# A change to a kernel

A Trainium2 kernel in raw Bass. Each change is traced through the code before it is run; then its result is given, and at the end why.

## The inputs

From the reference program:

~~~python
D_MODEL = 2048
BATCH = 1
SEQ = 512
DEPTH = 1
D_HEAD = 64
N_ATTN_HEADS = D_MODEL // 256
D_VALUE = 2 * D_HEAD
ATTN_WIDTH = N_ATTN_HEADS * D_VALUE
CONV_WIDTH = D_MODEL // 2
CONV_SIZE = 3
Q_BLOCK = 128
ROPE_THETA = 10000.0
NORM_EPS = 1e-5
DEEPNORM_ALPHA = (2.0 * DEPTH) ** 0.25
DEEPNORM_BETA = (8.0 * DEPTH) ** -0.25
SEG_WIDTHS = (ATTN_WIDTH, ATTN_WIDTH, ATTN_WIDTH, ATTN_WIDTH,
              CONV_WIDTH, CONV_WIDTH, CONV_WIDTH, CONV_WIDTH,
              D_MODEL, D_MODEL)
IN_WIDTH = sum(SEG_WIDTHS)
SEG_SPLITS = tuple(int(v) for v in np.cumsum(SEG_WIDTHS)[:-1])
kernel_name = "hybrid_diffattn_shortconv_gated_deepnorm"
_drawn_inputs = setup_inputs
def setup_inputs(seed: int = 0) -> dict:
    key = jax.random.key(seed)
    ks = jax.random.split(key, 20)
    f32 = jnp.float32
    L, D = DEPTH, D_MODEL
    nrm = lambda k, shape: jax.random.normal(k, shape, f32)
    x = nrm(ks[0], (BATCH, SEQ, D))
    c = nrm(ks[1], (BATCH, D))
    positions = jnp.broadcast_to(jnp.arange(SEQ, dtype=jnp.int32), (BATCH, SEQ))
    w_mod = nrm(ks[2], (L, D, 3 * D)) * (0.2 * D ** -0.5)
    b_mod = nrm(ks[3], (L, 3 * D)) * 0.02
    col_scale = jnp.concatenate([
        jnp.full((w,), DEEPNORM_BETA if i in (2, 6) else 1.0, f32)
        for i, w in enumerate(SEG_WIDTHS)])
    w_in = nrm(ks[4], (L, D, IN_WIDTH)) * (D ** -0.5) * col_scale
    lq1 = nrm(ks[5], (L, D_HEAD)) * 0.1
    lk1 = nrm(ks[6], (L, D_HEAD)) * 0.1
    lq2 = nrm(ks[7], (L, D_HEAD)) * 0.1
    lk2 = nrm(ks[8], (L, D_HEAD)) * 0.1
    subln_gain = 1.0 + 0.02 * nrm(ks[9], (L, D_VALUE))
    conv_w = nrm(ks[10], (L, CONV_SIZE, CONV_WIDTH)) * (CONV_SIZE ** -0.5)
    w_proj_a = nrm(ks[11], (L, ATTN_WIDTH, D)) * (DEEPNORM_BETA * ATTN_WIDTH ** -0.5)
    w_proj_b = nrm(ks[12], (L, CONV_WIDTH, D)) * (DEEPNORM_BETA * CONV_WIDTH ** -0.5)
    w_out = nrm(ks[13], (L, D, D)) * (DEEPNORM_BETA * D ** -0.5)
    ln_gain = 1.0 + 0.02 * nrm(ks[14], (L, D))
    ln_bias = 0.02 * nrm(ks[15], (L, D))
    return {"x": x, "c": c, "positions": positions, "w_mod": w_mod, "b_mod": b_mod,
            "w_in": w_in, "lambda_q1": lq1, "lambda_k1": lk1, "lambda_q2": lq2,
            "lambda_k2": lk2, "subln_gain": subln_gain, "conv_w": conv_w,
            "w_proj_a": w_proj_a, "w_proj_b": w_proj_b, "w_out": w_out,
            "ln_gain": ln_gain, "ln_bias": ln_bias}
def setup_inputs(seed=0):
    import zlib
    import numpy as np
    out = dict(_drawn_inputs(seed))
    spreads = {}
    factors = {'b_mod': 8.0,
     'lambda_q1': 200.0,
     'lambda_k1': 8.0,
     'lambda_q2': 8.0,
     'lambda_k2': 8.0,
     'subln_gain': 111.29,
     'conv_w': 4.026,
     'w_proj_a': 3.367,
     'w_proj_b': 4.109,
     'ln_gain': 21.425,
     'ln_bias': 21.331}
    for name, (base, spread) in spreads.items():
        noise = np.random.default_rng([zlib.crc32(name.encode()), seed]).standard_normal(out[name].shape)
        drawn = base * np.exp(spread * noise) if base else spread * noise
        out[name] = __import__('jax').numpy.asarray(drawn.astype(out[name].dtype))
    for name, factor in factors.items():
        out[name] = (out[name] * factor).astype(out[name].dtype)
    return out
~~~

## The kernel

This version passes the check below. Parts that the changes do not touch are left out, as marked.

~~~python
from contextlib import ExitStack
import numpy as np
import concourse.bass as bass
from concourse import mybir
F32 = mybir.dt.float32
F32R = mybir.dt.float32r
I32 = mybir.dt.int32
ALU = mybir.AluOpType
ACT = mybir.ActivationFunctionType
AX = mybir.AxisListType
P = 128
D = 2048
T = 512
KT = D // P
HEADS = 8
DH = 64
SEG = 1024
NT = T // P
COLS = 512
GATE_A, GATE_B = 8 * SEG, 8 * SEG + D
EPS = 1e-5
ALPHA = 2.0 ** 0.25
LAMBDA_INIT = 0.8 - 0.6
BIG = 3.0e38
RAW_START = 4
BASE = 1
GROUPS = 8
G_COLS = 2 * P
MOD_CHUNKS = 4
MOD_STEPS = 4
SCALE_SLOTS = 8
SHIFT_SLOTS = 4
SHIFTS = D // COLS
SCALE_STEPS = GROUPS * MOD_CHUNKS * MOD_STEPS
V_COLS = (896, 896, 1024, 1600)
V_FIRST = tuple(c * 5 // 8 for c in V_COLS)
LEAD = 3
SLOTS = 4
HC_HALVES, HC_BLOCKS = 16, 2
MERGE_HALVES, MERGE_BLOCKS = 12, 2
OUT_HALVES, OUT_BLOCKS = 8, 1
MERGES = D // COLS
G2 = GROUPS * 2 + 2
Q0 = G2 + 8
HEAD0 = Q0 + 8
FIRST_BLOCKS = 2
G_TILES = 3
SPILLED = 12
ENDS = SPILLED // 4
A0, A_BLOCK0 = HEAD0 + HEADS * HC_HALVES - HC_HALVES // 2, FIRST_BLOCKS + HEADS * HC_BLOCKS
A_END0 = A0 + MERGE_HALVES
A_END_BLOCK = A_BLOCK0 + MERGE_BLOCKS
B0, B_BLOCK0 = A_END0 + 4 * ENDS, A_END_BLOCK + ENDS
BIAS_PIECES = 6
SHIFT_BEFORE = (G2 + 2, G2 + 5, Q0 + 1, Q0 + 5)
O0, O_BLOCK0 = B0 + MERGES * MERGE_HALVES, B_BLOCK0 + MERGES * MERGE_BLOCKS
HALVES = O0 + (D // COLS) * OUT_HALVES
PHASE_TILES = ((3, 2), (1, 0))
SCORE_AT = {(0, 3): (0, 0), (0, 2): (1, 0), (1, 3): (2, 0), (1, 2): (3, 0),
            (0, 1): (0, 0), (0, 0): (0, 256), (1, 1): (1, 0), (1, 0): (1, 256)}
TURNED_AT = {3: (0, 0), 2: (1, 0), 0: (1, 384), 1: (2, 0)}
PROB_AT = {3: 0, 2: 512, 0: 896, 1: 1024}
PACKED = 1280
C_IDENT, C_MASK, C_FREQ, C_SIGN, C_WIDTH = 0, 128, 256, 257, 258
def constants():
    c = np.zeros((P, C_WIDTH), np.float32)
    c[:, C_IDENT:C_IDENT + P] = np.eye(P)
    q, k = np.meshgrid(np.arange(P), np.arange(P), indexing="ij")
    c[:, C_MASK:C_MASK + P] = np.where(k <= q, BIG, -BIG)
    freq = (10000.0 ** (-np.arange(0, DH, 2) / DH)).astype(np.float32)
    c[:, C_FREQ] = np.tile(freq, 4)
    c[:, C_SIGN] = np.where((np.arange(P) // 32) % 2 == 0, -1.0, 1.0)
    return c
def decoder_block(nc, x, xT, cT, positions, w_mod, b_mod, b_cols, w_in, lams, gain, conv_w, w_tail,
                  ln_gain, ln_bias, consts, out):
    ctx = ExitStack()
    with ctx:
        def sb(name, shape, dt=F32, scope=None):
            return (scope or ctx).enter_context(nc.sbuf_tensor(name, shape, dt))
        def sem(name):
            return ctx.enter_context(nc.semaphore(name))
# ... lines 82 to 86 left out
        gain_col, eps_col, one_col = cols3[:, 0:1], cols3[:, 1:2], cols3[:, 2:3]
# ... lines 88 to 99 left out
        raw = sb("raw", [P, 2, 4, COLS])
# ... lines 101 to 106 left out
        sin = sb("sin", [P, T])
        def stage(name_shapes):
            scope = ExitStack()
            made = [sb(n, s, d, scope) for n, s, d in name_shapes]
            scope.close()
            return made
        with ExitStack() as place:
            mod_sum = sb("mod_sum", [P, 2, 2, COLS], F32, place)
# ... lines 115 to 121 left out
        x_in, w_mod_in, lam_in = stage([("x_in", [P, KT, T], F32),
                                        ("w_mod_in", [P, SHIFT_SLOTS * MOD_STEPS * COLS], F32),
                                        ("lam_in", [P, 4, DH], F32)])
# ... lines 125 to 141 left out
        acc = ctx.enter_context(nc.psum_tensor("acc", [P, 4, COLS], F32))
        sc = ctx.enter_context(nc.psum_tensor("sc", [P, 3, 512], F32))
        misc = ctx.enter_context(nc.psum_tensor("misc", [P, 512], F32))
        g_raw = nc.dram_tensor("g_raw", (SPILLED * P, T), F32, kind="Internal").ap().rearrange(
            "(n p) t -> p n t", p=P)
        def scale_in(c):
            at = (c % SCALE_SLOTS) * MOD_STEPS * G_COLS
            return w_mod_in[:, at:at + MOD_STEPS * G_COLS].rearrange("p (k c) -> p k c", k=MOD_STEPS)
        def shift_in(d):
            at = (d % SHIFT_SLOTS) * MOD_STEPS * COLS
            return w_mod_in[:, at:at + MOD_STEPS * COLS].rearrange("p (k c) -> p k c", k=MOD_STEPS)
        def scores(m, t, first, last):
            b, c0 = SCORE_AT[m, t]
            return misc[:, c0 + first:c0 + last] if b == 3 else sc[:, b, c0 + first:c0 + last]
        ident = cst[:, C_IDENT:C_IDENT + P]
        mask = cst[:, C_MASK:C_MASK + P]
        b_in = sem("b_in")
        small_in = sem("small_in")
        ones_set = sem("ones_set")
        c_in = sem("c_in")
        x_landed = [sem("x_landed0"), sem("x_landed1")]
        bias_in = sem("bias_in")
        sums_clear = sem("sums_clear")
        scale_landed = [sem(f"scale_landed{s}") for s in range(SCALE_SLOTS)]
        shift_landed = [sem(f"shift_landed{s}") for s in range(SHIFT_SLOTS)]
        mod_step = sem("mod_step")
        shift_ready = sem("shift_ready")
        u2_full = sem("u2_full")
# ... lines 170 to 185 left out
        raw_landed = [sem("raw_landed0"), sem("raw_landed1")]
# ... lines 187 to 226 left out
        SMALL = 5
        block = ctx.enter_context(nc.Block())
        @block.gpsimd
        def _(pool):
            def store(n, first, tiles, source):
                pool.dma_start(g_raw[:, first:first + tiles, :], source).then_inc(g_stored[n], 16)
            for n in range(4):
                pool.wait_ge(bank_drained[n], 1 + BASE)
# ... lines 235 to 242 left out
            def gate_piece(i, m):
                pool.wait_ge(gate_free, i * 4 + (m + 1))
                pool.dma_start(gate_in[:, :],
                               w_mod[bass.ds(i * (2 * P) + (m // 2) * P, P),
                                     2 * D + (m % 2) * (D // 2):2 * D + (m % 2 + 1) * (D // 2)]
                               ).then_inc(gate_landed, 16)
            def bias_piece(i, j):
                pool.wait_ge(bias_free, i * BIAS_PIECES + (j + 3))
                pool.dma_start(bias_w[:, :],
                               w_in[bass.ds(i * (2 * P) + (j // 3) * P, P),
                                    GATE_A + (j % 3) * COLS:GATE_A + (j % 3 + 1) * COLS]
                               ).then_inc(bias_landed, 16)
# ... lines 255 to 273 left out
        def _(sp):
            sp.dma_start(c_col[:, :], cT).then_inc(c_in, 16)
            sp.dma_start(b_col[:, :], b_cols).then_inc(b_in, 16)
            def wait_raw(i, per, u):
                sp.wait_ge(lo_ready, i * (2 * per) + (2 * (u - 1) + RAW_START))
            def head_unit(s, col, raw_slot):
                rows = w_in[s * 4 * P:(s + 1) * 4 * P, 0:4 * SEG]
                quarter(rows, col, raw_slot)
            def conv_unit(s, col, raw_slot):
                rows = w_in[s * 4 * P:(s + 1) * 4 * P, 4 * SEG:8 * SEG]
                quarter(rows, col, raw_slot)
            def quarter(rows, col, raw_slot, tiles=4):
                view = rows.rearrange("(k p) (g c) -> p k g c", p=P, g=4)
                for k in range(tiles):
                    sp.dma_start(raw[:, raw_slot, k, :].rearrange("p (g c) -> p g c", g=4),
                                 view[:, k, :, bass.ds(col, P)]).then_inc(raw_landed[raw_slot], 16)
            def scale_chunk(c):
                g, n = divmod(c, MOD_CHUNKS)
                if c >= SCALE_SLOTS:
                    sp.wait_ge(mod_step, MOD_STEPS * (c - SCALE_SLOTS + 1))
                rows = w_mod[n * MOD_STEPS * P:(n + 1) * MOD_STEPS * P, D + g * G_COLS:D + (g + 1) * G_COLS]
                sp.dma_start(scale_in(c), rows.rearrange("(k p) c -> p k c", p=P)
                             ).then_inc(scale_landed[c % SCALE_SLOTS], 16)
            def shift_chunk(d):
                j, n = divmod(d, MOD_CHUNKS)
                if d < SHIFT_SLOTS:
                    sp.wait_ge(mod_step, SCALE_STEPS - MOD_STEPS * (SCALE_SLOTS - 2 * d - 2))
                else:
                    sp.wait_ge(mod_step, SCALE_STEPS + MOD_STEPS * (d - SHIFT_SLOTS + 1))
                rows = w_mod[n * MOD_STEPS * P:(n + 1) * MOD_STEPS * P, j * COLS:(j + 1) * COLS]
                sp.dma_start(shift_in(d), rows.rearrange("(k p) c -> p k c", p=P)
                             ).then_inc(shift_landed[d % SHIFT_SLOTS], 16)
            def plain_unit(w, r, col, i, per, unit):
                wait_raw(i, per, unit)
                sp.dma_start(raw[:, unit % 2], w[r * 4 * P:(r + 1) * 4 * P, bass.ds(col, COLS)].rearrange(
                    "(k p) c -> p k c", p=P)).then_inc(raw_landed[unit % 2], 64)
            for g in range(GROUPS):
                for n in range(MOD_CHUNKS):
                    scale_chunk(g * MOD_CHUNKS + n)
                    if n == 1:
                        sp.dma_start(x_in[:, 2 * g:2 * g + 2, :],
                                     xT[g * 2 * P:(g + 1) * 2 * P, :].rearrange("(k p) t -> p k t", p=P)
                                     ).then_inc(x_landed[g % 2], 16)
                    if n == 2:
                        if g >= 2:
                            wait_raw(0, 0, g)
                        rows = w_in[g * 2 * P:(g + 1) * 2 * P, GATE_A:GATE_A + (4 + G_TILES) * P].rearrange(
                            "(k p) c -> p k c", p=P)
                        sp.dma_start(raw[:, g % 2, 0:2, :], rows[:, :, 0:COLS]).then_inc(raw_landed[g % 2], 32)
                        sp.dma_start(raw[:, g % 2, 2:4, 0:G_TILES * P], rows[:, :, COLS:COLS + G_TILES * P]
                                     ).then_inc(raw_landed[g % 2], 32)
            wait_raw(0, 0, GROUPS)
            sp.dma_start(raw[:, 0, :, :].rearrange("p a (b c) -> p (a b) c", c=P),
                         w_in[:, GATE_A + (4 + G_TILES) * P:GATE_A + (5 + G_TILES) * P].rearrange(
                             "(k p) c -> p k c", p=P)).then_inc(raw_landed[0], 64)
            shift_chunk(0)
            shift_chunk(1)
            def gate_unit(r):
                plain_unit(w_in, r, GATE_A + 2 * COLS, 0, 0, G2 // 2 + r)
            def first_unit(r):
                wait_raw(0, 0, Q0 // 2 + r)
                head_unit(r, 0, (Q0 // 2 + r) % 2)
            gate_unit(0)
            shift_chunk(2)
            shift_chunk(3)
            sp.dma_start(cst[:, :], consts).then_inc(small_in, 16)
            sp.dma_start(sin[:, :].bitcast(I32), positions.broadcast_to([P, T])).then_inc(small_in, 16)
            sp.dma_start(conv_col[:, :], conv_w).then_inc(small_in, 16)
            sp.dma_start(gain_col[:, :], gain).then_inc(small_in, 16)
            sp.dma_start(lam_in[:, :, :].rearrange("p a d -> p (a d)"),
                         lams.broadcast_to([P, 4 * DH])).then_inc(small_in, 16)
            gate_unit(1)
            shift_chunk(4)
            gate_unit(2)
            for d in (5, 6, 7):
                shift_chunk(d)
            gate_unit(3)
            for d in (8, 9, 10):
                shift_chunk(d)
            first_unit(0)
            shift_chunk(11)
            shift_chunk(12)
            first_unit(1)
            shift_chunk(13)
            shift_chunk(14)
            first_unit(2)
            shift_chunk(15)
            first_unit(3)
            with sp.Fori(0, HEADS - 1) as i:
                for s in range(8):
                    unit = HEAD0 // 2 + s
                    wait_raw(i, 8, unit)
                    if s < 4:
# ... lines 367 to 388 left out
            for t in range(NT):
                for n in range(2):
                    cols = slice(n * V_FIRST[t], V_COLS[t] if n else V_FIRST[t])
                    sp.wait_ge(y_ready, 2 * t + n + 1)
                    sp.dma_start(out[t * P:(t + 1) * P, cols], res[:, t, cols]).then_inc(stored, 16)
                if t < NT - 1:
                    sp.wait_ge(pool_ready, t + 1)
                    sp.dma_start(out[t * P:(t + 1) * P, V_COLS[t]:D], res[:, t, V_COLS[t]:D]
                                 ).then_inc(stored, 16)
            sp.wait_ge(stored, 16 * 3 * NT)
        @block.scalar
        def _(act):
            def copy(dst, src):
                return act.activation(dst, src, ACT.Copy)
            def round_raw(f, i, per):
                unit = f // 2
                act.wait_ge(raw_landed[unit % 2], i * (16 * per) + 64 * (unit // 2 + 1))
                width = G_TILES * P if f < 2 * GROUPS and f % 2 else COLS
                copy(w_hi[:, f % SLOTS, :, 0:width],
                     raw[:, unit % 2, 2 * (f % 2):2 * (f % 2) + 2, 0:width]).then_inc(hi_ready, 1)
            def round_at(first, i, per, s):
                act.wait_ge(half_done, i * per + (first + s - LEAD + BASE))
                round_raw(first + s, i, per)
# ... lines 412 to 426 left out
                    act.wait_ge(bank_drained[n], i * 2 + (1 + FIRST_BLOCKS + BASE))
                    for g in range(4):
                        to = g ^ 1
                        ins = copy(turned[32 * to:32 * to + 32, :], plain[32 * g:32 * g + 32, :])
                    ins.then_inc(qk_swapped, 1)
            act.sem_inc(rms_ready, BASE)
            round_raw(0, 0, 0)
            round_raw(1, 0, 0)
            for g in range(GROUPS):
                act.wait_ge(mod_ready, g + 1)
                act.wait_ge(x_landed[g % 2], 16 * (g // 2 + 1))
                for k in (2 * g, 2 * g + 1):
                    act.activation(act_hi[:, k, :], x_in[:, k, :], ACT.Identity,
                                   scale=mod[:, KT + k:KT + k + 1]).then_inc(u_ready, 1)
                for f in (2 * g + 2, 2 * g + 3):
                    if f < SLOTS:
                        round_raw(f, 0, 0)
                    else:
                        round_at(f, 0, 0, 0)
            def drain_gates(block, last):
                dst = gate[:, :].rearrange("p (n t) -> p n t", n=4) if block == 0 else g_out
                if block:
                    act.wait_ge(g_stored[1], 16)
                    act.wait_ge(g_stored[2], 16)
                for n in range(4):
                    if n < 3:
                        act.wait_ge(bank_full[n], block + 1)
                    else:
                        act.wait_ge(half_done, last + 1 + BASE)
                    copy(dst[:, n, :], acc[:, n, :]).then_inc(bank_drained[n], 1)
            def add_shift(p):
                act.wait_ge(shift_ready, p // 2 + 1)
                act.wait_ge(half_done, G2 + p + 1 + BASE)
                for k in (2 * p, 2 * p + 1):
                    for dst in (act_hi, x_in):
                        ins = act.activation(dst[:, k, :], x_in[:, k, :], ACT.Identity,
                                             scale=mod[:, KT + k:KT + k + 1], bias=mod[:, k:k + 1])
                    ins.then_inc(u2_full, 1)
            round_at(G2, 0, 0, 0)
            drain_gates(0, 2 * GROUPS - 2)
            round_at(G2, 0, 0, 1)
            act.wait_ge(half_done, 2 * GROUPS + BASE)
            for n in range(G_TILES):
                ins = copy(g_out[:, n, :], sc[:, n, :])
            ins.then_inc(sc_drained, 1)
            round_at(G2, 0, 0, 2)
            round_at(G2, 0, 0, 3)
            act.wait_ge(half_done, G2 + BASE)
            copy(g_out[:, G_TILES, :], misc[:, :]).then_inc(o_drained, 1)
            for s in (4, 5, 6):
                round_at(G2, 0, 0, s)
            add_shift(0)
            round_at(G2, 0, 0, 7)
            add_shift(1)
            round_at(Q0, 0, 0, 0)
            round_at(Q0, 0, 0, 1)
            add_shift(2)
            round_at(Q0, 0, 0, 2)
            add_shift(3)
            drain_gates(1, Q0 - 1)
            round_at(Q0, 0, 0, 3)
            round_at(Q0, 0, 0, 4)
            add_shift(4)
            round_at(Q0, 0, 0, 5)
            add_shift(5)
            round_at(Q0, 0, 0, 6)
            round_at(Q0, 0, 0, 7)
            add_shift(6)
            add_shift(7)
            round_at(HEAD0, 0, 0, 0)
            act.wait_ge(lam_sem, 1)
            act.activation(lam_exp[:, :], lam_dot[:, :], ACT.Exp).then_inc(lam_sem, 1)
            for n, table in enumerate((cos, sin)):
                act.wait_ge(trig_ready, n + 1)
                act.activation(table[:, :], table[:, :], ACT.Sin).then_inc(sin_done, 1)
            act.wait_ge(sums_clear, 1)
            act.dma_start(gate[0:1, :], b_mod[0:1, 2 * D:3 * D]).then_inc(bias_in, 16)
            def attend_and_convolve(i, s):
# ... lines 505 to 517 left out
                if s == 4:
                    act.wait_ge(v_turned, i + 1 + BASE)
                    act.wait_ge(o_done, i + BASE)
                    copy(v_tok[:, :], misc[:, :]).then_inc(v_ready, 1)
                if s == 6:
                    act.wait_ge(p_turned, i + 1 + BASE)
                    act.wait_ge(o_done, i + BASE)
                    copy(prob_t[:, 0:512], sc[:, 0, :])
                    copy(prob_t[:, 512:1024], sc[:, 1, :])
                    copy(prob_t[:, 1024:1280], sc[:, 2, 0:256]).then_inc(pt_ready, 1)
                if s == 7:
                    act.wait_ge(o_done, i + 1 + BASE)
                    act.wait_ge(ya_done, i + BASE)
                    copy(o_f[:, :], misc[:, :])
                    act.activation(sq_hi[:, :], misc[:, :], ACT.Square)
                    act.activation(o_sq[:, :], misc[:, :], ACT.Square).then_inc(o_drained, 1)
                    act.wait_ge(bank_full[0], i * 2 + (2 + FIRST_BLOCKS))
                    act.wait_ge(yb_done, i + BASE)
# ... lines 536 to 622 left out
        def _(dve):
            count = [0, 0]
            def own(ins):
                ins.then_inc(step, 1)
                count[1] += 1
            def settle(i=0, per=0):
                dve.wait_ge(step, i * per + (count[0] + count[1]))
            def close(per, times=1):
                assert per == count[1], (per, count)
                count[0] += per * times
                count[1] = 0
            def lo_half(first, i, per, s):
                dve.wait_ge(hi_ready, i * per + (first + s + 1))
                f = first + s
                width = G_TILES * P if f < 2 * GROUPS and f % 2 else COLS
                ins = dve.tensor_tensor(w_lo[:, f % SLOTS, :, 0:width],
                                        raw[:, (f // 2) % 2, 2 * (f % 2):2 * (f % 2) + 2, 0:width],
                                        w_hi[:, f % SLOTS, :, 0:width].bitcast(F32), ALU.subtract)
                ins.then_inc(lo_ready, 1)
            for events in (qk_ready, ya_done, yb_done, p_ready, h_ready, *bank_drained):
                dve.sem_inc(events, BASE)
            dve.sem_inc(lo_ready, RAW_START)
            dve.sem_inc(gate_free, 1)
            dve.sem_inc(bias_free, 3)
            own(dve.memset(eps_col[:, :], EPS))
            dve.memset(one_col[:, :], 1.0).then_inc(ones_set, 1)
            dve.wait_ge(c_in, 16)
            def sum_chunk(q, n, rows, width):
                for a in range(MOD_STEPS):
                    e = MOD_STEPS * (MOD_CHUNKS * q + n) + a
                    dst = mod_sum[:, q % 2, a % 2, 0:width]
                    scale = c_col[:, MOD_STEPS * n + a:MOD_STEPS * n + a + 1]
                    if n == 0 and a < 2:
                        if q >= 2:
                            dve.wait_ge(mod_reduced, q - 1)
                        dve.tensor_scalar(dst, rows[:, a, :], scale, None, ALU.mult).then_inc(mod_step, 1)
                    else:
                        dve.wait_ge(mod_step, e - 1)
                        dve.scalar_tensor_tensor(dst, rows[:, a, :], scale, dst, ALU.mult, ALU.add
                                                 ).then_inc(mod_step, 1)
            def scale_sums(g, n):
                c = MOD_CHUNKS * g + n
                dve.wait_ge(scale_landed[c % SCALE_SLOTS], 16 * (c // SCALE_SLOTS + 1))
                sum_chunk(g, n, scale_in(c), G_COLS)
            def shift_sums(d):
                j, n = divmod(d, MOD_CHUNKS)
                dve.wait_ge(shift_landed[d % SHIFT_SLOTS], 16 * (d // SHIFT_SLOTS + 1))
                sum_chunk(GROUPS + j, n, shift_in(d), COLS)
            def scale_columns(g):
                dve.wait_ge(b_in, 16)
                dve.wait_ge(mod_reduced, g + 1)
                dve.scalar_tensor_tensor(mod[:, KT + 2 * g:KT + 2 * g + 2], misc[:, 2 * g:2 * g + 2], 1.0,
                                         b_col[:, KT + 2 * g:KT + 2 * g + 2], ALU.add, ALU.add
                                         ).then_inc(mod_ready, 1)
            def shift_columns(j):
                dve.wait_ge(mod_reduced, GROUPS + j + 1)
                four = slice(4 * j, 4 * j + 4)
                ins = dve.tensor_tensor(mod[:, four], sc[:, 0, four], b_col[:, four], ALU.add)
                ins.then_inc(shift_ready, 1)
            def scaled_lo(g):
                dve.wait_ge(x_landed[g % 2], 16 * (g // 2 + 1))
                dve.wait_ge(mod_ready, g + 1)
                for k in (2 * g, 2 * g + 1):
                    dve.wait_ge(u_ready, k + 1)
                    dve.scalar_tensor_tensor(act_lo[:, k, :], x_in[:, k, :], mod[:, KT + k:KT + k + 1],
                                             act_hi[:, k, :].bitcast(F32), ALU.mult, ALU.subtract
                                             ).then_inc(u_lo_ready, 1)
            def shifted_lo(p):
                for k in (2 * p, 2 * p + 1):
                    dve.wait_ge(u2_full, k + 1)
                    dve.tensor_tensor(act_lo[:, k, :], x_in[:, k, :], act_hi[:, k, :].bitcast(F32),
                                      ALU.subtract).then_inc(u2_lo_ready, 1)
            def lambda_dots():
                own(dve.tensor_tensor(lam_in[:, 0, :], lam_in[:, 0, :], lam_in[:, 1, :], ALU.mult))
                own(dve.tensor_tensor(lam_in[:, 2, :], lam_in[:, 2, :], lam_in[:, 3, :], ALU.mult))
                settle()
                own(dve.tensor_reduce(lam_dot[:, 0:1], lam_in[:, 0, :], AX.X, ALU.add))
                dve.tensor_reduce(lam_dot[:, 1:2], lam_in[:, 2, :], AX.X, ALU.add).then_inc(lam_sem, 1)
            ang, turns = gate[:, 0:T], gate[:, T:2 * T]
            def angles():
                own(dve.tensor_copy(ang, sin[:, :].bitcast(I32)))
                settle()
                own(dve.tensor_scalar(ang, ang, cst[:, C_FREQ:C_FREQ + 1], None, ALU.mult))
                settle()
            def bring_down(table, shift):
                two_pi = (6.28125, 1.9340515136718750e-03, 1.2556659146447340e-06)
                magic = 1.5 * 2.0 ** 23
                own(dve.tensor_scalar(turns, ang, 1.0 / (2 * np.pi), shift, ALU.mult, ALU.add))
                settle()
                own(dve.tensor_scalar(turns, turns, magic, magic, ALU.add, ALU.subtract))
                settle()
                own(dve.scalar_tensor_tensor(table[:, :], turns, -two_pi[0], ang, ALU.mult, ALU.add))
                settle()
                for part in two_pi[1:]:
                    own(dve.scalar_tensor_tensor(table[:, :], turns, -part, table[:, :], ALU.mult, ALU.add))
                    settle()
                own(dve.tensor_scalar(table[:, :], table[:, :], shift * 2 * np.pi, 3.1415925, ALU.add, ALU.min))
                settle()
                dve.tensor_scalar(table[:, :], table[:, :], -3.1415925, None, ALU.max).then_inc(trig_ready, 1)
            own(dve.memset(cos[:, 0:P], 1.0 / P))
            settle()
            own(dve.tensor_copy(mean_mat[:, :], cos[:, 0:P]))
            for n in range(MOD_CHUNKS):
                scale_sums(0, n)
            lo_half(0, 0, 0, 0)
            lo_half(1, 0, 0, 0)
            for g in range(GROUPS):
                if g < GROUPS - 1:
                    scale_sums(g + 1, 0)
                scale_columns(g)
                scaled_lo(g)
                if g < GROUPS - 1:
                    scale_sums(g + 1, 1)
                lo_half(2 * g + 2, 0, 0, 0)
                if g < GROUPS - 1:
                    scale_sums(g + 1, 2)
                lo_half(2 * g + 3, 0, 0, 0)
                if g < GROUPS - 1:
                    scale_sums(g + 1, 3)
            def lo_g(s):
                lo_half(G2, 0, 0, s)
            def lo_q(s):
                lo_half(Q0, 0, 0, s)
            lo_g(0)
            shift_sums(0)
            lo_g(1)
            shift_sums(1)
            shift_sums(2)
            lo_g(2)
            shift_sums(3)
            lo_g(3)
            shift_sums(4)
            shift_sums(5)
            lo_g(4)
            shift_sums(6)
            lo_g(5)
            shift_columns(0)
            shift_sums(7)
            lo_g(6)
            shift_sums(8)
            shifted_lo(0)
            lo_g(7)
            shift_sums(9)
            shifted_lo(1)
            lo_q(0)
            shift_columns(1)
            shift_sums(10)
            lo_q(1)
            shift_sums(11)
            shifted_lo(2)
            lo_q(2)
            shift_sums(12)
            shifted_lo(3)
            lo_q(3)
            shift_sums(13)
            lo_q(4)
            shift_columns(2)
            shift_sums(14)
            lo_q(5)
            shifted_lo(4)
            shift_sums(15)
            shifted_lo(5)
            lo_q(6)
            lo_q(7)
            shift_columns(3)
            dve.wait_ge(shift_ready, SHIFTS)
            dve.sem_inc(pt_ready, BASE)
            shifted_lo(6)
            shifted_lo(7)
            dve.wait_ge(small_in, 16 * SMALL)
            lambda_dots()
            dve.wait_ge(g_stored[0], 16)
            angles()
            bring_down(cos, 0.25)
            lo_half(HEAD0, 0, 0, 0)
            bring_down(sin, 0.0)
            dve.memset(gate[:, :], 0.0).then_inc(sums_clear, 1)
            for s in range(1, LEAD):
                lo_half(HEAD0, 0, 0, s)
            dve.wait_ge(lam_sem, 2)
            own(dve.tensor_scalar(neg_lam[:, :], lam_exp[:, 1:2], -LAMBDA_INIT, None, ALU.add))
            settle()
# ... lines 805 to 814 left out
            def bias_sum(i, j):
                dst = bias_acc[:, (j % 3) * COLS:(j % 3 + 1) * COLS]
                dve.wait_ge(bias_landed, i * (16 * BIAS_PIECES) + 16 * (j + 1))
                dve.wait_ge(bias_free, i * BIAS_PIECES + (j + 1))
                dve.scalar_tensor_tensor(dst, bias_w[:, :], mod[:, bass.ds(i * 2 + j // 3, 1)], dst,
                                         ALU.mult, ALU.add).then_inc(bias_free, 1)
            HC_STEPS = 26
            def rotate(i, settle_hc):
                dve.wait_ge(o_done, i + BASE)
                for n, (plain, turned, dst) in enumerate(((q_raw, q_rot, q_f), (k_raw, k_rot, k_f))):
                    dve.wait_ge(qk_swapped, i * 2 + n + 1)
                    own(dve.tensor_tensor(plain[:, :], plain[:, :], cos[:, :], ALU.mult))
                    own(dve.tensor_tensor(turned[:, :], turned[:, :], sin[:, :], ALU.mult))
                    settle_hc()
                    dve.tensor_tensor(dst[:, :], plain[:, :], turned[:, :], ALU.add).then_inc(qk_ready, 1)
            def attend_and_convolve(i, s, settle_hc, base):
                if s % 2 == 1:
# ... lines 832 to 835 left out
                    dve.scalar_tensor_tensor(dst, gate_in[:, :], c_col[:, bass.ds(i * 2 + m // 2, 1)],
                                             dst, ALU.mult, ALU.add).then_inc(gate_free, 1)
                if s in (2, 4):
                    phase = (s - 2) // 2
# ... lines 840 to 931 left out
            def split_y(y):
                for k in range(HEADS):
                    own(dve.tensor_copy(y_hi[:, k, :], y[:, k, :]))
                for k in range(HEADS):
                    dve.wait_ge(step, count[0] + count[1] - HEADS + 1 + k)
                    dve.tensor_tensor(y_lo[:, k, :], y[:, k, :], y_hi[:, k, :].bitcast(F32), ALU.subtract
                                      ).then_inc(y_split, 1)
            def gate_a(first_tile, full, full3, sigmoids=None):
                for n in range(4):
                    if n < 3:
                        dve.wait_ge(bank_full[n], full)
                    else:
                        dve.wait_ge(half_done, full3)
                    if sigmoids is not None:
                        dve.wait_ge(bank_drained[n], sigmoids)
                    else:
                        dve.wait_ge(sig_ready, first_tile + n + 1)
                    tile = h[:, first_tile + n, :]
                    dve.tensor_tensor(tile, acc[:, n, :], tile, ALU.mult).then_inc(bank_drained[n], 1)
# ... lines 951 to 955 left out
            for s in range(2, MERGE_HALVES):
# ... lines 957 to 959 left out
                if s == 9:
                    dve.wait_ge(bias_reduced, 1)
                    dve.tensor_copy(mod[:, KT:KT + SPILLED], misc[:, 0:SPILLED]).then_inc(bias_ready, 1)
            gate_a(SPILLED, A_BLOCK0 + 2, A0 + MERGE_HALVES + BASE, A_BLOCK0 + 1 + BASE)
            for e in range(ENDS):
# ... lines 965 to 975 left out
            def h_lo(k):
                dve.wait_ge(h_hi_ready, k + 1)
                dve.tensor_tensor(act_lo[:, k, :], h[:, k, :], act_hi[:, k, :].bitcast(F32), ALU.subtract
                                  ).then_inc(h_split, 1)
# ... lines 980 to 1002 left out
            OUT_STEPS = 2 * NT
            def residual(i, tiles, base):
                cols = bass.ds(i * COLS, COLS)
                for t in tiles:
# ... lines 1007 to 1018 left out
                for t in tiles:
                    dve.wait_ge(step, base + (count[0] + count[1] - (len(tiles) - 1)))
                    own(dve.bn_stats(stats[:, t, bass.ds(i, 1), :].rearrange("p a b -> p (a b)"),
                                     res[:, t, cols]))
# ... lines 1023 to 1049 left out
        def _(pe):
            def three(dst, a_hi, a_lo, b_hi, b_lo, first, last):
                pe.matmul(dst, a_hi, b_hi, start=first, stop=False)
                pe.matmul(dst, a_hi, b_lo, start=False, stop=False)
                return pe.matmul(dst, a_lo, b_hi, start=False, stop=last)
            def half(first, i, per, s, block0, blocks, at, n_halves, m_hi, m_lo, tokens=False):
                pe.wait_ge(lo_ready, i * per + (first + s + 1 + RAW_START))
                slot = (first + s) % SLOTS
                for n in range(4):
                    if at == 0:
                        pe.wait_ge(bank_drained[n], i * blocks + block0 + BASE)
                    for kk in range(2):
                        k = 2 * at + kk
                        cols = slice(n * P, (n + 1) * P)
                        ends = at == 0 and kk == 0, at == n_halves - 1 and kk == 1
                        if tokens:
                            ins = three(acc[:, n, :], m_hi[:, k, cols], m_lo[:, k, cols],
                                        w_hi[:, slot, kk, :], w_lo[:, slot, kk, :], *ends)
                        else:
                            ins = three(acc[:, n, :], w_hi[:, slot, kk, cols], w_lo[:, slot, kk, cols],
                                        m_hi[:, k, :], m_lo[:, k, :], *ends)
                    if n == 3:
                        ins.then_inc(half_done, 1)
                    elif at == n_halves - 1:
                        ins.then_inc(bank_full[n], 1)
            def gate_half(g):
                f = 2 * g + 1
                pe.wait_ge(lo_ready, f + 1 + RAW_START)
                for n in range(G_TILES):
                    cols = slice(n * P, (n + 1) * P)
                    for kk in range(2):
                        k = 2 * g + kk
                        ins = three(sc[:, n, :], w_hi[:, f % SLOTS, kk, cols], w_lo[:, f % SLOTS, kk, cols],
                                    act_hi[:, k, :], act_lo[:, k, :], k == 0, k == KT - 1)
                ins.then_inc(half_done, 1)
            for events in (v_turned, o_done, p_turned, scores_done, half_done):
                pe.sem_inc(events, BASE)
            pe.wait_ge(ones_set, 1)
            def reduce_sums(q, tiles, dst):
                pe.wait_ge(mod_step, (q + 1) * MOD_CHUNKS * MOD_STEPS)
                for n in range(tiles):
                    for a in range(2):
                        ins = pe.matmul(dst[:, n:n + 1], mod_sum[:, q % 2, a, n * P:(n + 1) * P],
                                        one_col[:, :], start=(a == 0), stop=(a == 1))
                ins.then_inc(mod_reduced, 1)
            for g in range(GROUPS):
                reduce_sums(g, 2, misc[:, 2 * g:2 * g + 2])
                if g:
                    gate_half(g - 1)
                pe.wait_ge(u_lo_ready, 2 * g + 2)
                half(0, 0, 0, 2 * g, 0, 0, g, 8, act_hi, act_lo)
            gate_half(GROUPS - 1)
            for a in range(2):
                f = G2 - 2 + a
# ... lines 1104 to 1109 left out
                                act_hi[:, k, :], act_lo[:, k, :], k == 0, k == KT - 1)
                ins.then_inc(half_done, 1)
            for f in range(G2, HEAD0):
                if f in SHIFT_BEFORE:
                    j = SHIFT_BEFORE.index(f)
                    pe.wait_ge(sc_drained, 1)
                    reduce_sums(GROUPS + j, 4, sc[:, 0, 4 * j:4 * j + 4])
                if f < Q0:
                    half(G2, 0, 0, f - G2, 1, 0, f - G2, 8, act_hi, act_lo)
                else:
                    pe.wait_ge(u2_lo_ready, 2 * (f - Q0) + 2)
                    half(Q0, 0, 0, f - Q0, 2, 0, f - Q0, 8, act_hi, act_lo)
            def attend(i, s):
                if s == 1:
# ... lines 1124 to 1207 left out
            for t in range(NT):
# ... lines 1209 to 1218 left out
                else:
                    ins.then_inc(half_done, SLOTS)
def kernel(x, c, positions, w_mod, b_mod, w_in, lambda_q1, lambda_k1, lambda_q2, lambda_k2,
           subln_gain, conv_w, w_proj_a, w_proj_b, w_out, ln_gain, ln_bias):
# ... lines 1223 to 1244 left out
    for name, v in arrays.items():
        v = np.ascontiguousarray(v)
        sent[f"in_{name}"] = v
        ins[name] = nc.dram_tensor(f"in_{name}", v.shape, mybir.dt.from_np(v.dtype), kind="ExternalInput").ap()
    out = nc.dram_tensor("out", (T, D), F32, kind="ExternalOutput").ap()
# ... lines 1250 to 1253 left out
~~~

## The check

Each version is built for the chip and then run in the instruction-level simulator with its race detector on. The run must end, and the outputs must be finite and agree with the reference within bounds. A version can fail by a data race, a semaphore race, a deadlock, NaN or inf, wrong values, a read of memory that it has not written, or a refusal by the build. The simulator fills memory that was never written with NaN and refuses most reads of bytes that still belong to an earlier tile.

## Change 1, to the kernel above

~~~diff
--- before.py
+++ after.py
@@ -52,7 +52,7 @@
 A_END_BLOCK = A_BLOCK0 + MERGE_BLOCKS
 B0, B_BLOCK0 = A_END0 + 4 * ENDS, A_END_BLOCK + ENDS
 BIAS_PIECES = 6
-SHIFT_BEFORE = (G2 + 2, G2 + 5, Q0 + 1, Q0 + 5)
+SHIFT_BEFORE = (G2 + 1, G2 + 4, G2 + 7, Q0 + 3)
 O0, O_BLOCK0 = B0 + MERGES * MERGE_HALVES, B_BLOCK0 + MERGES * MERGE_BLOCKS
 HALVES = O0 + (D // COLS) * OUT_HALVES
 PHASE_TILES = ((3, 2), (1, 0))
@@ -307,32 +307,40 @@
                 wait_raw(i, per, unit)
                 sp.dma_start(raw[:, unit % 2], w[r * 4 * P:(r + 1) * 4 * P, bass.ds(col, COLS)].rearrange(
                     "(k p) c -> p k c", p=P)).then_inc(raw_landed[unit % 2], 64)
-            for g in range(GROUPS):
-                for n in range(MOD_CHUNKS):
-                    scale_chunk(g * MOD_CHUNKS + n)
-                    if n == 1:
-                        sp.dma_start(x_in[:, 2 * g:2 * g + 2, :],
-                                     xT[g * 2 * P:(g + 1) * 2 * P, :].rearrange("(k p) t -> p k t", p=P)
-                                     ).then_inc(x_landed[g % 2], 16)
-                    if n == 2:
-                        if g >= 2:
-                            wait_raw(0, 0, g)
-                        rows = w_in[g * 2 * P:(g + 1) * 2 * P, GATE_A:GATE_A + (4 + G_TILES) * P].rearrange(
-                            "(k p) c -> p k c", p=P)
-                        sp.dma_start(raw[:, g % 2, 0:2, :], rows[:, :, 0:COLS]).then_inc(raw_landed[g % 2], 32)
-                        sp.dma_start(raw[:, g % 2, 2:4, 0:G_TILES * P], rows[:, :, COLS:COLS + G_TILES * P]
-                                     ).then_inc(raw_landed[g % 2], 32)
+            def x_pair(g):
+                sp.dma_start(x_in[:, 2 * g:2 * g + 2, :],
+                             xT[g * 2 * P:(g + 1) * 2 * P, :].rearrange("(k p) t -> p k t", p=P)
+                             ).then_inc(x_landed[g % 2], 16)
+            def pair_unit(g):
+                if g >= 2:
+                    wait_raw(0, 0, g)
+                rows = w_in[g * 2 * P:(g + 1) * 2 * P, GATE_A:GATE_A + (4 + G_TILES) * P].rearrange(
+                    "(k p) c -> p k c", p=P)
+                sp.dma_start(raw[:, g % 2, 0:2, :], rows[:, :, 0:COLS]).then_inc(raw_landed[g % 2], 32)
+                sp.dma_start(raw[:, g % 2, 2:4, 0:G_TILES * P], rows[:, :, COLS:COLS + G_TILES * P]
+                             ).then_inc(raw_landed[g % 2], 32)
+            for c in range(MOD_CHUNKS):
+                scale_chunk(c)
+            x_pair(0)
+            pair_unit(0)
+            for g in range(1, GROUPS):
+                scale_chunk(g * MOD_CHUNKS)
+                scale_chunk(g * MOD_CHUNKS + 1)
+                x_pair(g)
+                scale_chunk(g * MOD_CHUNKS + 2)
+                pair_unit(g)
+                scale_chunk(g * MOD_CHUNKS + 3)
             wait_raw(0, 0, GROUPS)
             sp.dma_start(raw[:, 0, :, :].rearrange("p a (b c) -> p (a b) c", c=P),
                          w_in[:, GATE_A + (4 + G_TILES) * P:GATE_A + (5 + G_TILES) * P].rearrange(
                              "(k p) c -> p k c", p=P)).then_inc(raw_landed[0], 64)
-            shift_chunk(0)
-            shift_chunk(1)
             def gate_unit(r):
                 plain_unit(w_in, r, GATE_A + 2 * COLS, 0, 0, G2 // 2 + r)
             def first_unit(r):
                 wait_raw(0, 0, Q0 // 2 + r)
                 head_unit(r, 0, (Q0 // 2 + r) % 2)
+            shift_chunk(0)
+            shift_chunk(1)
             gate_unit(0)
             shift_chunk(2)
             shift_chunk(3)
@@ -342,22 +350,23 @@
             sp.dma_start(gain_col[:, :], gain).then_inc(small_in, 16)
             sp.dma_start(lam_in[:, :, :].rearrange("p a d -> p (a d)"),
                          lams.broadcast_to([P, 4 * DH])).then_inc(small_in, 16)
+            for d in (4, 5, 6):
+                shift_chunk(d)
             gate_unit(1)
-            shift_chunk(4)
+            shift_chunk(7)
             gate_unit(2)
-            for d in (5, 6, 7):
-                shift_chunk(d)
+            shift_chunk(8)
+            shift_chunk(9)
             gate_unit(3)
-            for d in (8, 9, 10):
-                shift_chunk(d)
+            shift_chunk(10)
+            shift_chunk(11)
             first_unit(0)
-            shift_chunk(11)
             shift_chunk(12)
+            shift_chunk(13)
             first_unit(1)
-            shift_chunk(13)
             shift_chunk(14)
+            shift_chunk(15)
             first_unit(2)
-            shift_chunk(15)
             first_unit(3)
             with sp.Fori(0, HEADS - 1) as i:
                 for s in range(8):
@@ -430,15 +439,13 @@
                         ins = copy(turned[32 * to:32 * to + 32, :], plain[32 * g:32 * g + 32, :])
                     ins.then_inc(qk_swapped, 1)
             act.sem_inc(rms_ready, BASE)
-            round_raw(0, 0, 0)
-            round_raw(1, 0, 0)
             for g in range(GROUPS):
                 act.wait_ge(mod_ready, g + 1)
                 act.wait_ge(x_landed[g % 2], 16 * (g // 2 + 1))
                 for k in (2 * g, 2 * g + 1):
                     act.activation(act_hi[:, k, :], x_in[:, k, :], ACT.Identity,
                                    scale=mod[:, KT + k:KT + k + 1]).then_inc(u_ready, 1)
-                for f in (2 * g + 2, 2 * g + 3):
+                for f in (range(SLOTS) if g == 0 else (2 * g + 2, 2 * g + 3)):
                     if f < SLOTS:
                         round_raw(f, 0, 0)
                     else:
@@ -473,26 +480,26 @@
             round_at(G2, 0, 0, 3)
             act.wait_ge(half_done, G2 + BASE)
             copy(g_out[:, G_TILES, :], misc[:, :]).then_inc(o_drained, 1)
-            for s in (4, 5, 6):
-                round_at(G2, 0, 0, s)
+            round_at(G2, 0, 0, 4)
             add_shift(0)
+            round_at(G2, 0, 0, 5)
+            add_shift(1)
+            round_at(G2, 0, 0, 6)
             round_at(G2, 0, 0, 7)
-            add_shift(1)
+            add_shift(2)
             round_at(Q0, 0, 0, 0)
+            add_shift(3)
             round_at(Q0, 0, 0, 1)
-            add_shift(2)
             round_at(Q0, 0, 0, 2)
-            add_shift(3)
+            add_shift(4)
             drain_gates(1, Q0 - 1)
             round_at(Q0, 0, 0, 3)
-            round_at(Q0, 0, 0, 4)
-            add_shift(4)
-            round_at(Q0, 0, 0, 5)
             add_shift(5)
-            round_at(Q0, 0, 0, 6)
-            round_at(Q0, 0, 0, 7)
+            for s in (4, 5, 6):
+                round_at(Q0, 0, 0, s)
             add_shift(6)
             add_shift(7)
+            round_at(Q0, 0, 0, 7)
             round_at(HEAD0, 0, 0, 0)
             act.wait_ge(lam_sem, 1)
             act.activation(lam_exp[:, :], lam_dot[:, :], ACT.Exp).then_inc(lam_sem, 1)
@@ -647,27 +654,27 @@
             own(dve.memset(eps_col[:, :], EPS))
             dve.memset(one_col[:, :], 1.0).then_inc(ones_set, 1)
             dve.wait_ge(c_in, 16)
-            def sum_chunk(q, n, rows, width):
+            def sum_chunk(q, n, rows, width, sums):
                 for a in range(MOD_STEPS):
                     e = MOD_STEPS * (MOD_CHUNKS * q + n) + a
-                    dst = mod_sum[:, q % 2, a % 2, 0:width]
+                    dst = mod_sum[:, q % 2, a % sums, 0:width]
                     scale = c_col[:, MOD_STEPS * n + a:MOD_STEPS * n + a + 1]
-                    if n == 0 and a < 2:
+                    if n == 0 and a < sums:
                         if q >= 2:
                             dve.wait_ge(mod_reduced, q - 1)
                         dve.tensor_scalar(dst, rows[:, a, :], scale, None, ALU.mult).then_inc(mod_step, 1)
                     else:
-                        dve.wait_ge(mod_step, e - 1)
+                        dve.wait_ge(mod_step, e + 1 - sums)
                         dve.scalar_tensor_tensor(dst, rows[:, a, :], scale, dst, ALU.mult, ALU.add
                                                  ).then_inc(mod_step, 1)
             def scale_sums(g, n):
                 c = MOD_CHUNKS * g + n
                 dve.wait_ge(scale_landed[c % SCALE_SLOTS], 16 * (c // SCALE_SLOTS + 1))
-                sum_chunk(g, n, scale_in(c), G_COLS)
+                sum_chunk(g, n, scale_in(c), G_COLS, 2)
             def shift_sums(d):
                 j, n = divmod(d, MOD_CHUNKS)
                 dve.wait_ge(shift_landed[d % SHIFT_SLOTS], 16 * (d // SHIFT_SLOTS + 1))
-                sum_chunk(GROUPS + j, n, shift_in(d), COLS)
+                sum_chunk(GROUPS + j, n, shift_in(d), COLS, 1)
             def scale_columns(g):
                 dve.wait_ge(b_in, 16)
                 dve.wait_ge(mod_reduced, g + 1)
@@ -724,78 +731,86 @@
             own(dve.tensor_copy(mean_mat[:, :], cos[:, 0:P]))
             for n in range(MOD_CHUNKS):
                 scale_sums(0, n)
+            scale_columns(0)
+            scaled_lo(0)
             lo_half(0, 0, 0, 0)
+            scale_sums(1, 0)
             lo_half(1, 0, 0, 0)
-            for g in range(GROUPS):
-                if g < GROUPS - 1:
-                    scale_sums(g + 1, 0)
+            scale_sums(1, 1)
+            scale_sums(1, 2)
+            lo_half(2, 0, 0, 0)
+            lo_half(3, 0, 0, 0)
+            scale_sums(1, 3)
+            for g in range(1, GROUPS - 1):
+                scale_sums(g + 1, 0)
                 scale_columns(g)
+                scale_sums(g + 1, 1)
                 scaled_lo(g)
-                if g < GROUPS - 1:
-                    scale_sums(g + 1, 1)
                 lo_half(2 * g + 2, 0, 0, 0)
-                if g < GROUPS - 1:
-                    scale_sums(g + 1, 2)
+                scale_sums(g + 1, 2)
                 lo_half(2 * g + 3, 0, 0, 0)
-                if g < GROUPS - 1:
-                    scale_sums(g + 1, 3)
+                scale_sums(g + 1, 3)
             def lo_g(s):
                 lo_half(G2, 0, 0, s)
             def lo_q(s):
                 lo_half(Q0, 0, 0, s)
+            shift_sums(0)
+            scale_columns(GROUPS - 1)
+            scaled_lo(GROUPS - 1)
+            shift_sums(1)
+            lo_g(-2)
+            shift_sums(2)
+            lo_g(-1)
+            shift_sums(3)
             lo_g(0)
-            shift_sums(0)
             lo_g(1)
-            shift_sums(1)
-            shift_sums(2)
             lo_g(2)
-            shift_sums(3)
-            lo_g(3)
             shift_sums(4)
             shift_sums(5)
+            lo_g(3)
+            shift_columns(0)
+            shift_sums(6)
             lo_g(4)
-            shift_sums(6)
+            shift_sums(7)
+            shifted_lo(0)
             lo_g(5)
-            shift_columns(0)
-            shift_sums(7)
+            shifted_lo(1)
+            shift_sums(8)
             lo_g(6)
-            shift_sums(8)
-            shifted_lo(0)
+            shift_sums(9)
             lo_g(7)
-            shift_sums(9)
-            shifted_lo(1)
-            lo_q(0)
             shift_columns(1)
             shift_sums(10)
+            lo_q(0)
+            shifted_lo(2)
+            shift_sums(11)
             lo_q(1)
-            shift_sums(11)
-            shifted_lo(2)
+            shifted_lo(3)
+            shift_sums(12)
             lo_q(2)
-            shift_sums(12)
-            shifted_lo(3)
+            shift_columns(2)
+            shift_sums(13)
             lo_q(3)
-            shift_sums(13)
+            shifted_lo(4)
+            shift_sums(14)
             lo_q(4)
-            shift_columns(2)
-            shift_sums(14)
+            shifted_lo(5)
+            shift_sums(15)
             lo_q(5)
-            shifted_lo(4)
-            shift_sums(15)
-            shifted_lo(5)
             lo_q(6)
-            lo_q(7)
             shift_columns(3)
             dve.wait_ge(shift_ready, SHIFTS)
             dve.sem_inc(pt_ready, BASE)
+            dve.wait_ge(small_in, 16 * SMALL)
+            lambda_dots()
             shifted_lo(6)
             shifted_lo(7)
-            dve.wait_ge(small_in, 16 * SMALL)
-            lambda_dots()
             dve.wait_ge(g_stored[0], 16)
             angles()
             bring_down(cos, 0.25)
+            lo_q(7)
+            bring_down(sin, 0.0)
             lo_half(HEAD0, 0, 0, 0)
-            bring_down(sin, 0.0)
             dve.memset(gate[:, :], 0.0).then_inc(sums_clear, 1)
             for s in range(1, LEAD):
                 lo_half(HEAD0, 0, 0, s)
@@ -1085,15 +1100,15 @@
             for events in (v_turned, o_done, p_turned, scores_done, half_done):
                 pe.sem_inc(events, BASE)
             pe.wait_ge(ones_set, 1)
-            def reduce_sums(q, tiles, dst):
+            def reduce_sums(q, tiles, dst, sums):
                 pe.wait_ge(mod_step, (q + 1) * MOD_CHUNKS * MOD_STEPS)
                 for n in range(tiles):
-                    for a in range(2):
+                    for a in range(sums):
                         ins = pe.matmul(dst[:, n:n + 1], mod_sum[:, q % 2, a, n * P:(n + 1) * P],
-                                        one_col[:, :], start=(a == 0), stop=(a == 1))
+                                        one_col[:, :], start=(a == 0), stop=(a == sums - 1))
                 ins.then_inc(mod_reduced, 1)
             for g in range(GROUPS):
-                reduce_sums(g, 2, misc[:, 2 * g:2 * g + 2])
+                reduce_sums(g, 2, misc[:, 2 * g:2 * g + 2], 2)
                 if g:
                     gate_half(g - 1)
                 pe.wait_ge(u_lo_ready, 2 * g + 2)
@@ -1113,7 +1128,7 @@
                 if f in SHIFT_BEFORE:
                     j = SHIFT_BEFORE.index(f)
                     pe.wait_ge(sc_drained, 1)
-                    reduce_sums(GROUPS + j, 4, sc[:, 0, 4 * j:4 * j + 4])
+                    reduce_sums(GROUPS + j, 4, sc[:, 0, 4 * j:4 * j + 4], 1)
                 if f < Q0:
                     half(G2, 0, 0, f - G2, 1, 0, f - G2, 8, act_hi, act_lo)
                 else:
~~~

### Trace

**Step 1. The hunks in order.**
- `SHIFT_BEFORE` goes from (20, 23, 27, 31) to (19, 22, 25, 29), which moves PE's shift reductions into `sc[:, 0]`.
- SP: the loop is split into `x_pair` and `pair_unit`. Group 0 sends four scale chunks, then x, then raw. Shift chunks 4 to 15 are interleaved differently with `gate_unit` and `first_unit`.
- ACT: rounds 0 and 1 follow group 0's activations. `add_shift` calls move against `round_at` and `drain_gates(1)`.
- DVE: `sum_chunk` gets `sums` (2 for scale, 1 for shift). Its whole early order changes, and `lambda_dots`, `lo_q(7)` and `bring_down(sin)` move.
- PE: `reduce_sums` gets `sums`. No allocation changes.

**Step 2. Arithmetic of `sums`.** With sums=1, is each accumulate ordered behind the previous one? `dve.wait_ge(mod_step, e + 1 - sums)` gives e, so all e earlier steps have completed. With sums=2 it gives e-1, the former value. The first shift write, q=8, waits for `mod_reduced` ≥ 7, which means q=6 has left `mod_sum[:, 0]`. q=9 waits for 8, and q=11 waits for 10. PE reads only a=0, with start and stop both true, so the never-summed half is not read. `sums` agrees at every call: 2/2 for scale, 1/1 for shift.

**Step 3. Start-up.** DVE sums chunks 0 to 3 (mod_step 16). PE `reduce_sums(0)` gives mod_reduced 1, and `scale_columns(0)` gives mod_ready 1. ACT then needs x_landed[0] ≥ 16; `x_pair(0)` follows chunk 3 with no wait before it. `scaled_lo(0)` follows u_ready 1 and 2. ACT then rounds 0 to 3; pair units 0 and 1 have no `wait_raw`. DVE runs lo 0, chunk 4, lo 1, chunks 5 and 6, lo 2, lo 3, chunk 7. `pair_unit(2)` wants lo_ready ≥ 6, which is halves 0 and 1, and both precede chunk 8 on DVE.

**Step 4. Groups 1, 2, 6.**
- g=1: chunk 8 needs mod_reduced 1. `scale_columns(1)` needs 2, and mod_step 32 is already reached. lo 4 needs round 4, which wants half_done 2 (half 0), whose u_lo_ready 2 and lo_ready 5 exist.
- g=2: raw unit 3 comes behind chunk 14, which waits mod_step 28, and lo_ready 8. Both are met.
- g=6: chunks 28 to 31, lo 14, lo 15.

For g≥1 SP's order is the old one.

**Step 5. Does a moved x transfer confuse `x_landed`?** x0 and x2 share x_landed[0]. x2 follows chunk 9's wait, mod_step ≥ 8, in both versions. ACT reaches its wait for 16 only after mod_step 16, so in the old order too x2 could be issued before that wait. The change only brings x0's issue later, behind chunks 2 and 3. The Trainium skill warns that two DMAs in flight sharing one semaphore can fill each other's count, and that queue order is not completion order. This exposure is therefore real on the chip and stays open as a risk. It is not created by the diff, and the dependency edges between the two are unchanged.

**Step 6. Junction with the shifts.** `wait_raw(0,0,8)` wants lo_ready 18 (lo ≤ 13). Shift chunks 0 to 3 want mod_step 104, 112, 120, 128, which free scale slots 2d and 2d+1. `gate_unit(0)` wants 20 (lo ≤ 15), all before `shift_sums(0)`. `scale_columns(7)` needs mod_reduced 8; PE gets there with u_lo_ready 14 and mod_step 128. `lo_g(-2)` is f=16, wait hi_ready 17, full width, slot 0, raw 0: the same half as before. `lo_g(-1)` is f=17.

**Step 7. The first reduction, before f=19.** Could `sc_drained` be circular? ACT rounds 18 (half_done 16), drains block 0, rounds 19 (half_done 17) and copies `sc` after half 15. None of these needs f≥18. mod_step 144 is `shift_sums(3)`, ahead of lo 18. PE half 18 waits bank_drained 2, given by drain 0. No cycle.

**Step 8. Middle, DVE against SP and ACT.**
- lo 20 wants unit 10. SP first issues chunks 4, 5, 6 (132, 136, 140 = sums 0, 1, 2), then waits lo_ready 22 (lo ≤ 17). Met.
- lo 22 wants unit 11: chunk 7 (144), lo ≤ 19. Met.
- `shifted_lo(0)`: ACT has rounded 22, and `add_shift(0)` wants shift_ready 1 and half_done 20. `shift_columns(0)` is earlier. `shifted_lo(1)` wants half 19, whose lo is done; DVE does lo 23 first, which ACT rounds only after `add_shift(1)`, so that order works too.
- lo 24 wants unit 12: chunks 8 and 9 (148, 152 = sums 4, 5), lo ≤ 21. Met.
- Before f=22: mod_step 160 = sums 7. `shift_columns(1)` follows lo 25, whose round needs only half 21.

**Step 9. Late middle.** ACT `add_shift(2)` needs shift_ready 2, and `shift_columns(1)` precedes lo 26. Chunks 10 and 11 want 156 and 160; unit 13 wants lo ≤ 23. Before f=25: 176 = sums 11, done before `shift_columns(2)`. `add_shift(4)` needs shift_ready 3 and comes after round 28; DVE does lo 28, then columns 2, then lo 29. `drain_gates(1)` needs half 25; its lo is done and so is reduction 10. Round 29 needs half 25. lo 30 wants unit 15: chunks 14 and 15 (172, 176), lo ≤ 27. Met.

**Step 10. The end.** Before f=29: mod_step 192 = `shift_sums(15)`, before lo 31. Rounds 31 and 32 need halves 27 and 28, which need u2_lo_ready 4 and 6. `first_unit(3)` needs lo ≤ 29. `shift_columns(3)` precedes `shifted_lo(6)`; `add_shift(6)` follows round 32, whose lo precedes the columns. ACT's round 33 needs half 29 (u2_lo_ready 8), and round 34 needs half 30 (10). Neither waits for lo 33, so `lo_q(7)` after `bring_down(cos)` holds nothing up in a circle.

**Step 11. Overwrites and banks.** `add_shift(p)` still waits `G2 + p + 1 + BASE`, the half that reads tiles 2p and 2p+1. Can PE rewrite `sc` bank 0 while DVE reads it? `shift_columns(0)` comes before sums 6 and 7, columns 1 before 10 and 11, columns 2 before 13 to 15; each next reduction waits for the last of these steps. For `misc`, `scale_columns(g)` comes before the last chunks of g+1, and column 7 is shielded by u_lo_ready 16. The banks stay apart.

**Step 12. Scratch.** `lambda_dots` still waits `small_in`. `angles` still waits `g_stored[0]`, and `memset(gate)` stays after both tables. `settle()` counts follow the emitted order. SBUF aliases declared in left-out lines, and Pool's left-out waits, cannot be checked. The printed `sums_clear` and the shift_ready 4 wait keep their places after `shifted_lo(7)` and reduction 11 respectively.

**Step 13. Weighing.** No cycle, missing producer or bank clash was found, and one accumulator changes only fp32 rounding. The riskiest new access is the single-buffer shift accumulation, closed by the wait for `e + 1 - sums`. What remains is the shared `x_landed` count and the unseen aliases. The forecast is a pass.

Verdict before the run: it passes the check (chance of passing: 83 in 100).

### Result

The version failed with a semaphore race.

~~~text
SemaphoreRace: DVE (I-1639) waits for semaphore $104 x_landed0 >= 16, which can be met by SP (I-203) (incremented it to 16) and also by SP (I-217) (incremented it to 32): on hardware the wait may pass after either.
~~~

## Trying a fix

Step 5 found this: I-203 is `x_pair(0)` raising `x_landed0` to 16, I-217 is `x_pair(2)` raising it to 32, and I-1639 is `scaled_lo(0)`'s wait. Each transfer must be issued after its predecessor on that semaphore lands; `x_landed1` needs the same, so `x_pair` gets the wait.

~~~diff
--- before.py
+++ after.py
@@ -309,4 +309,6 @@
                     "(k p) c -> p k c", p=P)).then_inc(raw_landed[unit % 2], 64)
             def x_pair(g):
+                if g >= 2:
+                    sp.wait_ge(x_landed[g % 2], 16 * (g // 2))
                 sp.dma_start(x_in[:, 2 * g:2 * g + 2, :],
                              xT[g * 2 * P:(g + 1) * 2 * P, :].rearrange("(k p) t -> p k t", p=P)
~~~

Groups 2 and 3 wait for 16, groups 4 and 5 for 32, groups 6 and 7 for 48, so each later increment is ordered after those that the ACT and DVE waits count. The awaited transfer was issued earlier on SP and depends on nothing later, so no cycle arises. No memory or semaphore is added. A second fault in the reordered shifts, or under left-out aliases, could still show. Chance of passing: 83 in 100.

The patched version passed the check.

The run confirms that the new wait removes the race; it was not run on a chip. The patch cures the fault and keeps the reordering, giving up overlap between x transfers sharing a semaphore. From group 3 on it adds more order than needed. "`x_landed1` needs the same" is false: DVE sums chunk 6, issued after x1, before `scaled_lo(1)`. "Each transfer must" is too strong: sending x0 ahead of chunk 2 again would also do. Both corrections rest on the order described in the next section, and neither was run.

## Why change 1 failed

The Trainium skill gives the rule: two DMAs in flight on one semaphore can fill each other's count, so a chip is exposed too (not run) and x0 may be read partly stale. Before the change DVE first waited for chunk 2, sent behind x0 on the same 16 engines, whose increments land after their earlier writes. That the checker credits this order is inferred.

The trace in hindsight. Step 5 found the pair and dismissed it: "It is not created by the diff, and the dependency edges between the two are unchanged." It set the gate on x2 against ACT's `mod_step` 16, but never asked which of the DMAs that DVE and ACT had already waited for were sent behind x0. In the old order chunks 2 and 3 were; in the new order all four chunks go ahead of x0.

The printed diff shows this. The old DVE ran `lo_half(0, 0, 0, 0)`, `lo_half(1, 0, 0, 0)` and `scale_sums(1, 0)` before `scaled_lo(0)`. The old ACT ran `round_raw(0, 0, 0)` and `round_raw(1, 0, 0)` before its wait. In the new order neither engine first waits for a DMA issued after x0. Step 5's claim that the change "only brings x0's issue later" is therefore false: the consumers' waits moved as well.

Step 3 walked the exact place but tested only whether the wait could be met, not by which increments. Step 4 is right that groups from 1 on keep SP's order: chunk 4g+2 still follows x of group g and is summed before `scaled_lo(g)`.

Step 8 misreads ACT: it says that lo 23 is one "which ACT rounds only after `add_shift(1)`", but `round_at(G2, 0, 0, 5)` is round 23 and stands before `add_shift(1)`. That slip has no part in this fault, since DVE takes lo 23 and `shifted_lo(1)` in that same order. Step 13's "What remains is the shared `x_landed` count" should have decided the forecast; the patched version orders exactly that count.

To carry over. An increment that a wait did not count is safe when it is ordered after the wait, or after the increments that the wait counted. When a change reorders DMAs or their consumers around a semaphore shared by several transfers, check this for each wait. List also which full-count completions of later DMAs of the same queue on the same engines the waiting engine had already seen. Moving the wait ahead of them, or the awaited transfer behind those DMAs, can remove the only order that kept the next transfer on that semaphore from standing in for the first.
